# A change to a kernel

A Trainium2 kernel in raw Bass. Each change is traced through the code before it is run; then its result is given, and at the end why.

## The inputs

From the reference program:

~~~python
D_MODEL = 1024
BATCH = 1
SEQ = 256
DEPTH = 2
GRID_W = 64
CTX_LEN = 256
N_MIXERS = 4
N_MOD = 9
BLOCK_Q = 128
ROPE_BASE = 10000.0
EPS = 1e-6
NEG_INF = -1e30
D_FF = 2816
GQA_HEADS = 16
GQA_KV_HEADS = 4
GQA_HEAD_DIM = 64
GQA_WINDOW = 128
DIFF_HEADS = 8
DIFF_HEAD_DIM = 64
HGRN_HEADS = 8
HGRN_KEY_DIM = 128
HGRN_VAL_DIM = D_MODEL // HGRN_HEADS
HGRN_CHUNK = 64
MLA_HEADS = 16
MLA_Q_LORA = 256
MLA_KV_LORA = 256
MLA_NOPE = 64
MLA_ROPE = 32
MLA_V_DIM = 64
RET_HEADS = 4
RET_DK = 128
RET_DV = 128
RET_CHUNK = 128
RET_THETA = 10000.0
DIL_HEADS = 8
DIL_DH = 64
DIL_PATTERNS = ((128, 1), (512, 4), (2048, 16))
DIL_BLOCK = 128
ROPE_THETA = 500000.0
ROT_DIM = DIL_DH // 4
GLA_HEADS = 4
GLA_DK = (D_MODEL // 2) // GLA_HEADS
GLA_DV = D_MODEL // GLA_HEADS
GLA_LOWRANK = 16
GLA_TAU = 16.0
GLA_CHUNK = 64
FFN_HIDDEN = 2816
EVEN_IN = sum(EVEN_SIZES)
EVEN_MIX = RET_HEADS * RET_DV + DIL_HEADS * DIL_DH
GLA_IN = sum(GLA_SIZES)
GLA_MIX = GLA_HEADS * GLA_DV
def setup_inputs(seed=0):
    out = dict(first_inputs(seed))
    for name, value in second_inputs(seed + 1).items():
        if name != "x":
            out[name + "_2"] = value
    return out
def setup_inputs(seed=0):
    import zlib
    import numpy as np
    out = dict(_drawn_inputs(seed))
    spreads = {}
    factors = {'gqa_sinks': 8.0, 'diff_subln_w': 2.794, 'gla_b_a_2': 2.782}
    for name, (base, spread) in spreads.items():
        noise = np.random.default_rng([zlib.crc32(name.encode()), seed]).standard_normal(out[name].shape)
        drawn = base * np.exp(spread * noise) if base else spread * noise
        out[name] = jnp.asarray(drawn.astype(out[name].dtype))
    for name, factor in factors.items():
        out[name] = (out[name] * factor).astype(out[name].dtype)
    return out
~~~

## The kernel

This version passes the check below. Parts that the changes do not touch are left out, as marked.

~~~python
import math
from contextlib import ExitStack
import numpy as np
import concourse.bass as bass
from concourse import mybir
F32 = mybir.dt.float32
F32R = mybir.dt.float32r
U32 = mybir.dt.uint32
ACTF = mybir.ActivationFunctionType
ALU = mybir.AluOpType
AX = mybir.AxisListType
P = 128
S = 256
D = 1024
DT = D // P
# ... lines 16 to 26 left out
H_GLA, GLA_DV, GLA_C, GLA_R = 4, 256, 64, 16
ADA_FIRST = 20
ADA_TILES = NMOD * DT
# ... lines 30 to 53 left out
def constants():
# ... lines 55 to 72 left out
    c["dil_mask"] = np.where(count > 0, np.log(np.maximum(count, 1)) * 8.0, NEG).reshape(2, P, S).transpose(1, 0, 2)
    decay = np.zeros((P, H_RET, 384))
    for h in range(H_RET):
        log_g = np.log(1.0 - 2.0 ** (-5.0 - h))
        m = np.where(dist >= 0, np.exp(log_g * np.maximum(dist, 0)), 0.0).T * 128 ** -0.5
# ... lines 78 to 84 left out
    return {k: np.ascontiguousarray(v.astype(v.dtype if v.dtype == np.uint32 else np.float32)) for k, v in c.items()}
# ... lines 86 to 89 left out
class Gemm:
    def __init__(self, kind, iters, k, t, src, rhs=None, ready=None, dst=None, gate=None, hid0=0, i0=0, ada=None, scale=None):
# ... lines 92 to 95 left out
        self.kind, self.iters, self.k, self.t, self.src, self.rhs, self.ready = kind, iters, k, t, src, rhs, ready
        self.dst, self.gate, self.hid0, self.i0 = dst, gate, hid0, i0
        self.ada = ada
# ... lines 99 to 108 left out
def build(nc, A):
    ctx = ExitStack()
    with ctx:
        def sem(name):
            return ctx.enter_context(nc.semaphore(name))
        def sb(name, shape, dt=F32, stack=ctx):
            return stack.enter_context(nc.sbuf_tensor(name, shape, dt))
        xT = sb("xT", [P, DT, 2 * S])
        XH = sb("XH", [P, DT, 2 * S], F32R)
        XL = sb("XL", [P, DT, 2 * S], F32R)
        raw = sb("raw", [P, 4, DT, P])
        WH = sb("WH", [P, 4, DT, P], F32R)
        WL = sb("WL", [P, 4, DT, P], F32R)
        mods = sb("mods", [P, 2 * ADA_TILES, 2])
        scaleA = sb("scaleA", [P, 2, 3, DT, 2])
# ... lines 124 to 135 stand in the diff
        ident = sb("ident", [P, P])
        sq = sb("sq", [P, 2, 2 * S])
        rstd = sb("rstd", [P, 2 * S])
# ... lines 139 to 144 stand in the diff
        def arena(*specs):
            stack = ExitStack()
# ... lines 147 to 153 stand in the diff
         g_max, g_nm, g_es, g_sum, g_den) = arena(
            ("g_proj", [P, 12, 2 * S], F32), ("g_ks", [P, 2, 2 * S], F32), ("g_vn", [P, 4, KV_GQA, HD], F32),
            ("g_mask", [P, 2, P], F32), ("g_maskr", [P, 2, P], F32R), ("g_identr", [P, P], F32R),
# ... lines 157 to 160 left out
        (d_q, d_kv, d_vn, d_o, d_ss, d_lam, d_lw, d_cos, d_sin, d_rot, d_p, d_pt, d_small) = arena(
# ... lines 162 to 164 left out
        (r_proj, r_vn, r_vm, r_o, l_o, r_mask, r_dmask, r_sm, r_cos, r_sin, r_rot, l_cos, l_sin, l_rot, l_s, l_pt, l_small) = arena(
# ... lines 166 to 169 left out
        (a_proj, a_vn, a_kn, a_o, a_la, a_zm, a_b, a_el, a_st, a_sm, a_sum, a_mask, a_low, a_w2, a_ba, a_vm,
         a_wr, a_wh, a_wl) = arena(
# ... lines 172 to 179 left out
        psum = ctx.enter_context(nc.psum_tensor("bank", [P, 8, 512], F32))
        bank = [psum[:, i, :] for i in range(8)]
        in_loaded = sem("in_loaded")
        x_loaded = sem("x_loaded")
        raw_ready = [sem(f"raw_ready{b}") for b in range(4)]
        ada_in = [sem(f"ada_in{s}") for s in range(2)]
# ... lines 186 to 193 stand in the diff
        csil_ready = sem("csil_ready")
        setup_done = sem("setup_done")
        h_done = sem("h_done")
# ... lines 197 to 217 left out
        gemms = []
        state = {"p0": 0, "e0": 0, "r0": 0, "norms": 0, "hid": 0, "split": 0, "mul": 0, "scaled": 0, "a0": ADA_FIRST // 4}
        steps = []
        def add(g):
# ... lines 222 to 230 left out
            if g.ada is not None:
                state["a0"] += g.iters
            gemms.append(g)
# ... lines 234 to 241 left out
        def norm(t, weight, shift=None, mode="split"):
            n = dict(i=state["norms"], t=t, weight=weight, shift=shift, mode=mode, h0=state["split"],
                     last=gemms[-1] if gemms and gemms[-1].kind == "res" and steps[-1][0] != "norm" else None)
# ... lines 245 to 261 left out
        def ffn(n, t, gate, wg, wu, wd, ada=((KH, None),)):
            ready, hid0, i0 = (lambda k: (n_low, n["h0"] + k + 1)), state["hid"], 0
            for iters, tile in ada:
                def src(i, kind, b, i0=i0):
                    return at((wg, wu)[b % 2], i * 2 + (2 * i0 + b // 2))
# ... lines 267 to 275 left out
        def proj(n, w, iters, t, dst, col0=0, groups=None, side=None):
            src = (lambda i, _, b: at(w, i * 4 + (col0 // P + b))) if groups is None else (
# ... lines 278 to 333 left out
        last = (2 * ADA_TILES - A2) // 4
# ... lines 335 to 416 left out
        def v_groups(m):
# ... lines 418 to 424 left out
            if m == 2:
                for tile0, c0 in ((24, 512), (8, 0)):
                    for t in range(2):
                        out.append(([r_proj[:, tile0 + i, t * P:(t + 1) * P] for i in range(4)],
                                    r_vn[:, t, c0:c0 + 512].rearrange("p (g n) -> p g n", g=4)))
            if m == 3:
                for c0 in (0, 4):
                    for t in range(2):
                        out.append(([a_proj[:, 8 + c0 + i, t * P:(t + 1) * P] for i in range(4)],
                                    a_vn[:, t, c0 * P:c0 * P + 512].rearrange("p (g n) -> p g n", g=4)))
# ... lines 435 to 457 left out
        def rope_from(m, n):
            return gemms[first_proj[1]] if m == 1 and n < 4 else last_proj[m]
# ... lines 460 to 462 left out
            total += 16 * len(consts[m])
            tables_at[m] = total
        turn_before_mix = {0: 2, 1: 5, 2: 8, 3: 11}
# ... lines 466 to 479 stand in the diff
                        if g is gemms[0] and isinstance(i, int) and i == 0 and j < 3:
                            continue
                        if g.p0 > 0 or not isinstance(i, int):
                            sp.wait_ge(split_done, i * g.n + (g.p0 + j - 3))
# ... lines 484 to 490 stand in the diff
                        load(i)
                else:
                    with sp.Fori(1, g.iters) as i:
                        load(i)
# ... lines 495 to 503 stand in the diff
                    if name is None:
                        pool.wait_ge(gs["zero"], 1)
                        pool.dma_start(a_wr[:, :, 0:GLA_R], A["gla_w_low"]).then_inc(tables, 16)
                    else:
                        src = A[name]
                        d = dst[tuple([slice(None)] * len(dst.shape))]
                        pool.dma_start(d, src).then_inc(tables, 16)
            def cosines(m, n):
                src, tile, _, cos, _ = ropes[m][n]
# ... lines 513 to 515 left out
                if n >= 2:
                    pool.wait_ge(roped[m], n - 1)
                nc.gpsimd.tensor_tensor(rope_cos[m][:, n % 2, :].rearrange("p (e n) -> p e n", e=2), src[:, tile:tile + 2, 0:S],
                                        cos[:, :].rearrange("p (o n) -> p o n", o=1).to_broadcast([P, 2, S]),
# ... lines 520 to 526 stand in the diff
                    pool.dma_start(a_rows[:, t % 2, :].rearrange("p (k n) -> p k n", k=DT), at("ada_t", t)).then_inc(ada_in[t % 2], 16)
            def gather_squares(n):
                t = n["t"]
                for k in range(1, DT - 1):
# ... lines 531 to 535 left out
                    nc.gpsimd.tensor_tensor(sq[:, 0, 0:t], sq[:, 0, 0:t], sq[:, 1, 0:t], ALU.add).then_inc(sq_sum, 2 if k == 1 else 1)
            for kind, what in steps:
                if kind == "gemm" and what.norm:
                    gather_squares(what.norm)
                if kind == "gemm" and what.kind == "up" and what.ada is not None:
# ... lines 541 to 544 left out
                    for n in range(len(ropes[what])):
                        cosines(what, n)
            pool.wait_ge(tables, tables_at[3])
        @block.tensor
# ... lines 549 to 569 stand in the diff
                nc.tensor.matmul(o, WH[:, j % 4, k, :], high, start=start, stop=False)
                nc.tensor.matmul(o, WH[:, j % 4, k, :], low, start=False, stop=False)
                return nc.tensor.matmul(o, WL[:, j % 4, k, :], high, start=False, stop=stop)
            def piece(g, i, j, b, first):
# ... lines 574 to 612 left out
            def keep_running(count):
                for _ in range(count):
                    nc.tensor.matmul(bank[7][:, 0:P], ident[:, :], ident[:, :], start=True, stop=True)
# ... lines 616 to 638 left out
            def side(g, what, n):
# ... lines 640 to 642 left out
                elif what == "v":
# ... lines 644 to 656 left out
                    for j, blk in enumerate(blocks):
                        last = nc.tensor.transpose(v_bank(m, n)[:, j * P:(j + 1) * P], blk, ident[:, :])
# ... lines 659 to 676 left out
            def rope_turn(m, n):
                src, tile, rot, _, _ = ropes[m][n]
# ... lines 679 to 686 left out
                nc.tensor.matmul(rope_bank(m, n).rearrange("p (e n) -> p e n", e=2), rot[:, :], src[:, tile:tile + 2, 0:S], start=True,
                                 stop=True).then_inc(rot_done[m], 1)
            def norm_sums(n):
# ... lines 690 to 701 stand in the diff
                pe.wait_ge(res_done, g.r0 + 2)
            seven = {"rope": 0, "v": 0, "pair": 0}
            def free_seven():
# ... lines 705 to 710 left out
            def dil_step(n):
# ... lines 712 to 720 left out
                if 1 <= n <= len(L_JOBS):
# ... lines 722 to 725 left out
                    for c in range(2):
                        last = nc.tensor.transpose(bank[5][:, c * P:(c + 1) * P], l_s[:, s % 4, c * P:(c + 1) * P], ident[:, :])
# ... lines 728 to 741 left out
                if o is not None:
# ... lines 743 to 745 left out
                    for t in range(2):
                        last = nc.tensor.transpose(bank[7][:, t * P:(t + 1) * P], l_o[:, t, o * P:(o + 1) * P], ident[:, :])
                    last.then_inc(l_sem["o_turned"], 1)
            def gqa_scores(s):
# ... lines 750 to 762 left out
                if t < 2:
                    for m in range(2):
                        c0 = P if t == 0 else 0
# ... lines 766 to 908 left out
            def gla_sums():
                pe.wait_ge(gs["la"], 1)
                for h in range(H_GLA):
                    for t in range(2):
                        c0 = (h % 2) * S + t * P
# ... lines 914 to 937 left out
            def gla_out(h):
# ... lines 939 to 944 left out
                for e in range(2):
# ... lines 946 to 949 left out
                    for n in range(1, 4):
                        c0 = e * 256 + n * 64
                        last = nc.tensor.matmul(o[:, c0:c0 + 64], a_st[:, h % 2, n - 1, e * P:(e + 1) * P],
# ... lines 953 to 983 left out
        def _(act):
            count = [0]
            def link(ins):
                count[0] += 1
                ins.then_inc(act_self, 1)
# ... lines 989 to 997 stand in the diff
                if g.p0 + j > 3 or not isinstance(i, int) or i > 0:
                    act.wait_ge(piece_done, q - 3)
                nc.scalar.activation(WH[:, b, 0:g.depth(j), :], raw[:, b, 0:g.depth(j), :], ACTF.Copy).then_inc(h_done, 1)
            def body(g, i, after):
                q = i * g.n + g.p0
                t = g.t
                for j, (kind, b) in enumerate(g.order):
                    if g.kind == "up" and b % 2 == 0 and g.scale:
                        act.wait_ge(act_bank, 2 * (g.e0 + i) + (3 + b // 2))
                        nc.scalar.activation(sg[:, b // 2, 0:t], sg[:, b // 2, S:S + t], ACTF.Silu).then_inc(sg_ready, 1)
                    elif g.kind == "up" and b % 2 == 0:
                        act.wait_ge(piece_done, q + (j + 1))
                        nc.scalar.activation(sg[:, b // 2, 0:t], bank[b][:, 0:t], ACTF.Silu).then_inc(act_bank, 1)
                    if g.kind == "proj" and b % 2 == 0 and not g.scale:
                        act.wait_ge(piece_done, q + (j + 1))
                        nc.scalar.activation(g.dst[:, bass.ds(tile_of(g, i, b), 1), 0:t], bank[b][:, 0:t].rearrange("p (o n) -> p o n", o=1),
                                             ACTF.Copy).then_inc(act_bank, 1)
# ... lines 1015 to 1028 left out
            def side(g, what, n):
                m = g.mix
                if what == "v":
                    act.wait_ge(v_turned[m], n + 1)
                    nc.scalar.activation(v_groups(m)[n][1], v_bank(m, n).rearrange("p (g n) -> p g n", g=4),
                                         ACTF.Copy).then_inc(v_stored[m], 1)
                elif what == "swap":
                    act.wait_ge(kswap, n + 1)
                    nc.scalar.activation(g_ks[:, n, :], bank[6 + n], ACTF.Copy).then_inc(kswap_stored, 1)
                elif what == "softplus":
                    act.wait_ge(gs["znabs"], 2)
                    link(nc.scalar.activation(a_la[:, :, :], a_la[:, :, :], ACTF.Exp))
                    nc.scalar.activation(a_la[:, :, :], a_la[:, :, :], ACTF.Ln, bias=ones_1[:, 0:1]).then_inc(gs["ln"], 1)
# ... lines 1042 to 1048 left out
                elif what == "kturn":
                    for t in range(2):
                        act.wait_ge(gs["kturn"], t + 1)
                        nc.scalar.activation(a_kn[:, t, :], bank[4 + t][:, :], ACTF.Copy).then_inc(gs["kstore"], 1)
# ... lines 1053 to 1061 left out
            def gla_silu(h):
# ... lines 1063 to 1065 left out
                nc.scalar.activation(gate, gate, ACTF.Silu).then_inc(gs["silu"], 1)
            def scaled_high(n, k):
                act.wait_ge(res_done, x_ready(n, k))
                nc.scalar.activation(XH[:, k, S:2 * S], xT[:, k, 0:S], ACTF.Copy, scale=n["weight"](k, 0)).then_inc(n_high, 1)
            def square(n, k):
# ... lines 1071 to 1073 left out
                nc.scalar.activation(sq[:, min(k, 1), 0:t], xT[:, k, 0:t], ACTF.Square).then_inc(sq_ready, 1)
            def hidden(g, i, half):
                f = i * 2 + (2 * g.i0 + half)
                act.wait_ge(dve_bank, 2 * (g.e0 + i) + (3 + half))
                nc.scalar.activation(HH[:, bass.ds(f, 1), 0:g.t], hf[:, half:half + 1, 0:g.t], ACTF.Copy).then_inc(hid_high, 1)
# ... lines 1079 to 1096 left out
            def norm_act(n):
                t = n["t"]
                for k in range(DT if not n["last"] else 0):
                    if k == 0 and n["i"] == 0:
                        act.wait_ge(x_loaded, 16)
# ... lines 1102 to 1105 left out
                    nc.scalar.activation(sq[:, k % 2, 0:t], xT[:, k, 0:t], ACTF.Square).then_inc(sq_ready, 1)
                act.wait_ge(sq_sum, DT * n["i"] + DT)
                nc.scalar.activation(rstd[:, 0:t], bank[6][:, 0:t], ACTF.Sqrt, bias=eps[:, 0:1]).then_inc(n_root, 1)
                if n["mode"] != "split" or n["defer"]:
                    return
# ... lines 1111 to 1119 stand in the diff
                        for half in range(t // S):
                            cs = slice(half * S, half * S + S)
                            last = nc.scalar.activation(XH[:, k, cs], tn[:, k % 2, cs], ACTF.Identity, bias=n["shift"](k, half))
                    else:
                        last = nc.scalar.activation(XH[:, k, 0:t], tn[:, k % 2, 0:t], ACTF.Copy)
# ... lines 1125 to 1130 stand in the diff
                    act.wait_ge(l_sem["turned"], s + 1)
                    if s >= 2:
                        act.wait_ge(l_sem["o_done"], s - 1)
                    nc.scalar.activation(l_pt[:, s % 2, :], bank[5][:, 0:S], ACTF.Copy).then_inc(l_sem["pt"], 1)
                if n < len(L_JOBS):
                    act.wait_ge(l_sem["nm"], n + 1)
                    nc.scalar.activation(l_s[:, n % 4, :], l_s[:, n % 4, :], ACTF.Exp, bias=l_small[:, n, 0:1], scale=HD ** -0.5,
                                         accum_out=l_small[:, n, 2:3]).then_inc(l_sem["exp"], 1)
                o = dil_pair(n - 3)
                if o is not None:
                    act.wait_ge(l_sem["o_turned"], o + 1)
                    nc.scalar.activation(XH[:, 4 + o, 0:S], bank[7][:, 0:S], ACTF.Copy).then_inc(l_sem["o_high"], 1)
            def ret_silu(n):
# ... lines 1144 to 1146 left out
                nc.scalar.activation(gate, gate, ACTF.Silu).then_inc(rs["silu"], 1)
            def mix0():
                n = len(G_JOBS)
                for s in range(n + 4):
                    if s >= 6 and s % 3 == 0:
                        pair_high((s - 6) // 3)
                    if 2 <= s < n + 2:
# ... lines 1154 to 1156 left out
                        nc.scalar.activation(g_pt[:, s % 2, :, :], psum[:, 4:6, :], ACTF.Copy).then_inc(g_sem["pt"], 1)
                    if s < n:
# ... lines 1159 to 1165 left out
                        for m in range(2):
                            for c in range(parts):
                                i = m * parts + c
                                last = nc.scalar.activation(p[:, m, c, :], logits[:, m, c, :], ACTF.Exp, bias=nm[:, i:i + 1],
# ... lines 1170 to 1174 left out
            def pair_high(p):
                act.wait_ge(g_sem["o_done"], 3 * p + 3)
                nc.scalar.activation(XH[:, p, :], bank[6 + p % 2], ACTF.Copy).then_inc(g_sem["x_high"], 1)
            def mix1():
                n = len(D_JOBS)
                for s in range(n + 5):
                    if 2 <= s < n + 2:
# ... lines 1182 to 1184 left out
                        nc.scalar.activation(d_pt[:, s % 2, :], bank[4 + s % 2], ACTF.Copy).then_inc(d_sem["pt"], 1)
# ... lines 1186 to 1204 left out
                nc.scalar.activation(d_ss[:, :], d_ss[:, :], ACTF.Sqrt, scale=1.0 / P, bias=eps[:, 0:1]).then_inc(dif_root, 1)
# ... lines 1206 to 1209 left out
            def mix2():
# ... lines 1211 to 1213 left out
                for s in range(1, H_RET + 3):
# ... lines 1215 to 1222 left out
                    if 2 <= s <= H_RET + 1:
# ... lines 1224 to 1227 left out
                        nc.scalar.activation(tn[:, h % 2, 0:S], bank[6 + h % 2][:, 0:S], ACTF.Sqrt, bias=eps[:, 0:1]).then_inc(rs["root"], 1)
                    if s >= 3:
                        h = s - 3
                        act.wait_ge(rs["on"], h + 1)
                        nc.scalar.activation(XH[:, h, 0:S], r_o[:, h, :], ACTF.Copy).then_inc(rs["high"], 1)
            def mix3():
                gla_silu(3)
                nc.scalar.activation(root_seed[:, :], eps[:, :], ACTF.Sqrt)
                for s in range(1, H_GLA + 3):
# ... lines 1237 to 1242 left out
                    if 2 <= s <= H_GLA + 1:
# ... lines 1244 to 1247 left out
                        nc.scalar.activation(tn[:, h % 2, 0:S], bank[6 + h % 2][:, 0:S], ACTF.Sqrt, bias=eps[:, 0:1]).then_inc(gs["root"], 1)
                    if s >= 3:
                        h = s - 3
                        act.wait_ge(gs["on"], h + 1)
                        nc.scalar.activation(XH[:, 2 * h:2 * h + 2, 0:S], a_o[:, 2 * h:2 * h + 2, :], ACTF.Copy).then_inc(gs["high"], 1)
# ... lines 1253 to 1265 left out
            act.dma_start(A["out"].rearrange("(k p) n -> p k n", p=P), xT[:, :, 0:S]).then_inc(out_done, 16)
            act.wait_ge(out_done, 16)
        @block.vector
        def _(dve):
            count = [0]
            def link(ins):
                count[0] += 1
                ins.then_inc(dve_self, 1)
                dve.wait_ge(dve_self, count[0])
            turns = [0]
            def release():
                turns[0] += 1
                nc.vector.memset(token[:, turns[0]:turns[0] + 1], 0.0).then_inc(arena_free, 1)
# ... lines 1279 to 1284 stand in the diff
            nc.vector.memset(token[:, 0:1], 0.0).then_inc(act_bank, 2)
            nc.vector.memset(a_acc[:, :, :], 0.0).then_inc(ada_sum, 2)
            def low(g, i, j):
                b = j % 4
                dve.wait_ge(h_done, i * g.n + (g.p0 + j + 1))
                d = g.depth(j)
                nc.vector.tensor_tensor(WL[:, b, 0:d, :], raw[:, b, 0:d, :], WH[:, b, 0:d, :].bitcast(F32),
# ... lines 1292 to 1335 stand in the diff
                    dve.wait_ge(ada_out, i + g.a0)
                for half in range(2):
                    dve.wait_ge(ada_sum, i * 8 + (2 * (g.ada - ADA_FIRST + b) + half + 2))
                    nc.vector.tensor_tensor_reduce(out=a_prod[:, :], in0=a_rows[:, b % 2, :], in1=c_all[:, half, :], scale=1.0,
                                                          scalar=0.0, op0=ALU.mult, op1=ALU.add, accum_out=a_acc[:, b, half:half + 1]).then_inc(ada_sum, 1)
            def ada_keep(g, i):
                tile = i * 4 + g.ada
                dve.wait_ge(ada_sum, i * 8 + (2 * (g.ada - ADA_FIRST) + 10))
                bias = cols[:, bass.ds(tile + ab, 4)].rearrange("p (n o) -> p n o", o=1).to_broadcast([P, 4, 2])
                nc.vector.tensor_tensor(mods[:, bass.ds(tile, 4), :], a_acc[:, :, :], bias, ALU.add).then_inc(ada_out, 1)
            def derive(t0, t1):
                dve.wait_ge(ada_out, t1 // 4)
                for l in range(2):
                    for n in range(3):
                        m0 = l * ADA_TILES + 3 * n * DT
                        if t0 < m0 + 2 * DT <= t1:
                            w0 = COL_AT["norm_w"] + (3 * l + n) * DT
                            w = cols[:, w0:w0 + DT].rearrange("p (n o) -> p n o", o=1).to_broadcast([P, DT, 2])
                            link(nc.vector.scalar_tensor_tensor(out=scaleA[:, l, n], in0=mods[:, m0 + DT:m0 + 2 * DT, :], scalar=1.0,
                                                                in1=w, op0=ALU.add, op1=ALU.mult))
                        if t0 < m0 + 3 * DT <= t1:
                            link(nc.vector.tensor_scalar(gates[:, l, n], mods[:, m0 + 2 * DT:m0 + 3 * DT, :],
                                                         1.0 if n == 1 else 0.5, None, ALU.mult))
            dve.wait_ge(in_loaded, 48)
            release()
            def body(g, i, after):
                q, t = i * g.n + g.p0, g.t
                for j, (kind, b) in enumerate(g.order):
                    if g.kind == "up":
                        half = b // 2
                        if b % 2 == 0 and g.scale:
                            dve.wait_ge(piece_done, q + (j + 1))
                            nc.vector.tensor_tensor(sg[:, half, S:S + t], bank[b][:, 0:t], rstd[:, 0:t], ALU.mult).then_inc(act_bank, 1)
                        if b % 2:
# ... lines 1370 to 1375 left out
                            nc.vector.tensor_tensor(hf[:, half, 0:t], sg[:, half, 0:t], bank[b][:, 0:t], ALU.mult).then_inc(dve_bank, 1)
# ... lines 1377 to 1384 left out
                    if g.kind == "res" and (b % 3 == 2 or not g.down):
                        dve.wait_ge(piece_done, q + (j + 1))
                        d = res_tile(g, i, b)
                        src = bank[4 + d_bank(g, b)]
                        if g.scale:
                            src = tn[:, d_bank(g, b), S:2 * S]
# ... lines 1391 to 1446 left out
            def norm_dve(n):
                t, i0 = n["t"], DT * n["i"]
                if n["i"] == 0:
                    dve.wait_ge(x_loaded, 16)
# ... lines 1451 to 1519 left out
            def rope(m, n):
                src, tile, _, _, sin = ropes[m][n]
# ... lines 1522 to 1531 left out
                nc.vector.tensor_tensor(src[:, tile:tile + 2, 0:S], rt, rope_cos[m][:, n % 2, :].rearrange("p (e n) -> p e n", e=2),
                                        ALU.add).then_inc(roped[m], 1)
            def gqa_max(s):
# ... lines 1535 to 1547 left out
                nc.vector.tensor_tensor(g_es[:, s, 0:2 * n].rearrange("p (m t) -> p m t", m=2), nm.rearrange("p (m t) -> p m t", m=2),
                                        sink, ALU.add).then_inc(g_sem["es_in"], 1)
# ... lines 1550 to 1566 left out
            def mix0():
                dve.wait_ge(tables, tables_at[0])
                nc.vector.tensor_copy(g_maskr[:, :, :], g_mask[:, :, :]).then_inc(g_sem["consts"], 1)
                nc.vector.tensor_copy(g_identr[:, :], ident[:, :]).then_inc(g_sem["consts"], 1)
# ... lines 1571 to 1597 left out
            def diff_comb(s):
# ... lines 1599 to 1602 left out
                nc.vector.scalar_tensor_tensor(out=d_p[:, s % 2, 0, :], in0=d_p[:, s % 2, 1, :], scalar=sm[:, 5:6],
                                               in1=d_p[:, s % 2, 0, :], op0=ALU.mult, op1=ALU.add).then_inc(d_sem["comb"], 1)
# ... lines 1605 to 1609 left out
            def mix1():
# ... lines 1611 to 1622 left out
                for i in range(4):
                    o = d_o[:, :, i * 256:i * 256 + 256].rearrange("p t (h n) -> p t h n", h=2)
                    inv = d_ss[:, :].rearrange("p (t h o) -> p t h o", t=2, o=1)[:, :, 2 * i:2 * i + 2, :]
                    nc.vector.tensor_tensor(o, o, inv.to_broadcast([P, 2, 2, P]), ALU.mult).then_inc(dif_scaled, 1)
# ... lines 1627 to 1680 left out
            def gla_bd(_):
# ... lines 1682 to 1684 left out
                nc.vector.tensor_tensor(e3, b3[:, :, GLA_C - 1:GLA_C].to_broadcast([P, 16, GLA_C]), b3, ALU.subtract).then_inc(gs["bd"], 1)
# ... lines 1686 to 1707 left out
            def mix3():
                for s in range(H_GLA + 3):
                    if s < H_GLA:
# ... lines 1711 to 1716 left out
                        for n in range(3):
                            if n == 0:
                                nc.vector.tensor_copy(a_st[:, h % 2, 0, :], gla_kv(h, n)).then_inc(gs["st"], 1)
                            else:
                                dve.wait_ge(gs["st"], 3 * h + n)
                                c0 = n * GLA_C + GLA_C - 1
                                nc.vector.scalar_tensor_tensor(out=a_st[:, h % 2, n, :], in0=a_st[:, h % 2, n - 1, :],
                                                               scalar=a_eb[:, h, c0:c0 + 1], in1=gla_kv(h, n),
                                                               op0=ALU.mult, op1=ALU.add).then_inc(gs["st"], 1)
# ... lines 1726 to 1731 left out
                    if 2 <= s <= H_GLA + 1:
# ... lines 1733 to 1735 left out
                        link(nc.vector.reciprocal(root, root))
                        nc.vector.tensor_tensor(d, d, root.rearrange("p (o n) -> p o n", o=1).to_broadcast([P, 2, S]),
# ... lines 1738 to 1760 left out
_PLAIN = ["gqa_w_in", "gqa_w_out", "diff_w_in", "diff_w_out", "ab_w_in_2", "ab_w_out_2", "gla_w_out_2"]
def tiled(w, k, n=P):
    w = np.asarray(w)
    w = w.reshape(w.shape[0] // (k * P), k, P, w.shape[1] // n, n)
    return np.ascontiguousarray(w.transpose(3, 0, 2, 1, 4).reshape(-1, P, k, n))
def kernel(**inputs):
    import concourse.bacc as bacc
    from concourse.bass_utils import run_bass_kernel_spmd as run
    def col(a):
        return np.asarray(a).reshape(-1, P).T
    arrays = {n: tiled(inputs[n][0], DT) for n in _PLAIN}
    gla_in = np.asarray(inputs["gla_w_in_2"])[0]
    arrays["gla_w_in_2"] = tiled(gla_in[:, 0:3072], DT)
    arrays["gla_w_low"] = np.ascontiguousarray(gla_in[:, 3072:3072 + GLA_R].reshape(DT, P, GLA_R).transpose(1, 0, 2))
    for m in ("gate", "up", "down"):
        parts = [(f"ffn_w_{m}{s}", inputs[f"ffn_w_{m}"][s // 2, s % 2]) for s in range(4)]
        parts += [(f"ffn_{q}_w_{m}_2{l}", inputs[f"ffn_{q}_w_{m}_2"][l]) for q in ("pre", "post") for l in range(2)]
        for name, w in parts:
            if m != "down":
                arrays[name] = tiled(w, DT)
            else:
# ... lines 1782 to 1789 stand in the diff
    arrays["xT"] = np.ascontiguousarray(np.concatenate([np.asarray(inputs["x"])[0].T, np.asarray(inputs["ctx"])[0].T], 1))
    packed = {"norm_w": col(inputs["norm_w"]), "final_norm_w": col(inputs["final_norm_w"]), "ada_b": col(inputs["ada_b"]),
              "pre2": col(inputs["ffn_pre_norm_2"]), "mix2": col(inputs["mix_norm_2"]), "post2": col(inputs["ffn_post_norm_2"]),
              "final2": col(inputs["final_norm_2"]), "subln": col(inputs["diff_subln_w"]),
              "sinks": np.broadcast_to(np.asarray(inputs["gqa_sinks"]).reshape(1, -1), (P, H_GQA))}
    arrays["cols"] = np.ascontiguousarray(np.concatenate([packed[n] for n in COLS], 1))
    arrays["c_cols"] = np.ascontiguousarray(np.stack([col(inputs["c"]), col(inputs["c_ctx"])], 2))
    arrays["diff_lambda"] = np.ascontiguousarray(np.asarray(inputs["diff_lambda"])[0].T)
    arrays["gla_w_a2_2"] = np.ascontiguousarray(np.asarray(inputs["gla_w_a2_2"])[0])
    arrays["gla_b_a_2"] = np.ascontiguousarray(np.asarray(inputs["gla_b_a_2"]))
    arrays.update(constants())
    nc = bacc.Bacc("TRN2", target_bir_lowering=False, num_devices=1, dynamic_dma_scratch_size=2048)
    A = {n: nc.dram_tensor(f"in_{n}", a.shape, mybir.dt.from_np(a.dtype), kind="ExternalInput").ap() for n, a in arrays.items()}
    A["out"] = nc.dram_tensor("out_T", (D, S), F32, kind="ExternalOutput").ap()
    build(nc, A)
    r = run(nc, [{f"in_{n}": a for n, a in arrays.items()}], core_ids=[0])
    return np.ascontiguousarray(r.results[0]["out_T"].T).reshape(1, S, D)
~~~

## The check

Each version is built for the chip and then run in the instruction-level simulator with its race detector on. The run must end, and the outputs must be finite and agree with the reference within bounds. A version can fail by a data race, a semaphore race, a deadlock, NaN or inf, wrong values, a read of memory that it has not written, or a refusal by the build. The simulator fills memory that was never written with NaN and refuses most reads of bytes that still belong to an earlier tile. The race detector takes semaphore waits and drains, with what follows from them, as order. Queue order serves between TensorE's matmuls and transposes, except in the row-tile case below; on another engine it does not order a compute instruction's write after an earlier compute instruction's read, whatever the distance. It also counts as data races, when nothing orders them, two engines on one PSUM bank and 32-partition quadrant, reads included; two matmuls from different row tiles of one tiling mode into one bank and quadrant; and two Pool instructions in which different Q7 cores both read or both write the same 16 partitions, the cores being counted from each operand's start partition. A wait on an engine's compute instruction covers its earlier compute instructions. Most reads of SBUF or PSUM bytes last written under another tensor's name are refused, padding included.

## Change 1, to the kernel above

~~~diff
--- before.py
+++ after.py
@@ -124,12 +124,11 @@
         gates = sb("gates", [P, 2, 3, DT, 2])
         halves = sb("halves", [P, 2, DT])
         cols = sb("cols", [P, N_COLS])
-        csil = sb("csil", [P, DT, 2])
         c_all = sb("c_all", [P, 2, D])
         a_rows = sb("a_rows", [P, 2, D])
         a_prod = sb("a_prod", [P, D], mybir.dt.bfloat16)
         a_acc = sb("a_acc", [P, 4, 2])
-        f_acc = sb("f_acc", [P, 12, 2])
+        f_acc = sb("f_acc", [P, 4, 2])
         ones_d = sb("ones_d", [P, P])
         ones_e = sb("ones_e", [P, P])
         ones_1 = sb("ones_1", [P, P])
@@ -139,6 +138,8 @@
         tn = sb("tn", [P, 2, 2 * S])
         sg = sb("sg", [P, 2, 2 * S])
         hf = tn
+        csil = sg[:, 1, 0:S].rearrange("p (k m) -> p k m", k=DT)
+        c_raw = sg[:, 1, S:S + 2 * DT].rearrange("p (k m) -> p k m", k=DT)
         eps = sb("eps", [P, 1])
         token = sb("token", [P, 16])
         root_seed = sb("root_seed", [P, 1])
@@ -147,7 +148,7 @@
             got = [sb(n, s, d, stack) for n, s, d in specs]
             stack.close()
             return got
-        f_nat, f_t = arena(("f_nat", [P, 2, DT, 512], F32), ("f_t", [P, 12, D], F32))
+        f_nat, f_t = arena(("f_nat", [P, DT, 2 * D], F32), ("f_t", [P, 4, D], F32))
         HH, HL = arena(("HH", [P, FT, 2 * S], F32R), ("HL", [P, FT, 2 * S], F32R))
         rope_t = lambda n: [(f"{n}_cos", [P, S], F32), (f"{n}_sin", [P, S], F32), (f"{n}_rot", [P, P], F32)]
         (g_proj, g_ks, g_vn, g_mask, g_maskr, g_identr, g_swap, g_rt, g_rc, g_nsink, g_cos, g_sin, g_rot, g_p, g_pt,
@@ -186,8 +187,7 @@
         ada_sum = sem("ada_sum")
         call_loaded = sem("call_loaded")
         call_ready = sem("call_ready")
-        f_in = [sem(f"f_in{c}") for c in range(6)]
-        F_IN = [(0, 32), (1, 32), (2, 64), (2, 64), (3, 64), (3, 64), (4, 32), (5, 32)]
+        f_in = [sem(f"f_in{k}") for k in range(DT)]
         f_gates_in = sem("f_gates_in")
         f_rows, f_copied, f_dot = sem("f_rows"), sem("f_copied"), sem("f_dot")
         ada_out = sem("ada_out")
@@ -466,14 +466,11 @@
         block = ctx.enter_context(nc.Block())
         @block.sync
         def _(sp):
-            sp.dma_start(c_all[:, :, :], A["c_all"]).then_inc(call_loaded, 16)
-            for c in range(8):
-                sp.dma_start(f_t[:, c, :], A["ada_f"][c]).then_inc(f_in[F_IN[c][0]], 16)
-                k = 2 * (c % 4)
-                sp.dma_start(f_nat[:, c // 4, k:k + 2, :], A["ada_n"][c // 4, :, k:k + 2, :]).then_inc(f_in[F_IN[c][0]], 16)
-                if c == 3:
-                    for j in range(3):
-                        sp.dma_start(raw[:, j, :, :], gemms[0].src(0, "w", j)).then_inc(raw_ready[j], 16)
+            sp.dma_start(xT[:, :, :], A["xT"].rearrange("(k p) n -> p k n", p=P)).then_inc(x_loaded, 16)
+            for k in range(DT):
+                sp.dma_start(f_nat[:, k, :], A["ada_n"][k]).then_inc(f_in[k], 16)
+                if 3 <= k < 6:
+                    sp.dma_start(raw[:, k - 3, :, :], gemms[0].src(0, "w", k - 3)).then_inc(raw_ready[k - 3], 16)
             for g in gemms:
                 def load(i):
                     for j, (kind, b) in enumerate(g.order):
@@ -484,7 +481,8 @@
                         sp.dma_start(raw[:, j % 4, 0:g.depth(j), :], g.src(i, kind, b)).then_inc(raw_ready[j % 4], 16)
                 load(0)
                 if g is gemms[0]:
-                    for c in range(8, 12):
+                    sp.dma_start(c_all[:, :, :], A["c_all"]).then_inc(call_loaded, 16)
+                    for c in range(4):
                         sp.dma_start(f_t[:, c, :], A["ada_f"][c]).then_inc(f_gates_in, 16)
                 if g.side:
                     for i in range(1, g.iters):
@@ -495,9 +493,8 @@
         @block.gpsimd
         def _(pool):
             pool.dma_start(cols[:, :], A["cols"]).then_inc(in_loaded, 16)
-            pool.dma_start(csil[:, :, :], A["c_cols"]).then_inc(in_loaded, 16)
+            pool.dma_start(c_raw[:, :, :], A["c_cols"]).then_inc(in_loaded, 16)
             pool.dma_start(ident[:, :], A["ident"]).then_inc(in_loaded, 16)
-            pool.dma_start(xT[:, :, :], A["xT"].rearrange("(k p) n -> p k n", p=P)).then_inc(x_loaded, 16)
             def load_tables(m):
                 pool.wait_ge(arena_free, turn_before_mix[m])
                 for dst, name in consts[m]:
@@ -520,7 +517,7 @@
                                         ALU.mult).then_inc(cos_done[m], 1)
             def ada_load(g):
                 if g is gemms[0]:
-                    pool.wait_ge(f_rows, 2)
+                    pool.wait_ge(f_rows, 1)
                 for t in range(g.ada - ADA_FIRST, g.ada - ADA_FIRST + 4 * g.iters):
                     if t > 1:
                         pool.wait_ge(ada_sum, 2 * t)
@@ -549,21 +546,18 @@
         def _(pe):
             pe.wait_ge(setup_done, 1)
             pe.wait_ge(csil_ready, 1)
-            def first_chunks(c0, c1):
-                for c in range(c0, c1):
-                    pe.wait_ge(f_in[F_IN[c][0]], F_IN[c][1])
-                    for k in range(2 * (c % 4), 2 * (c % 4) + 2):
-                        last = nc.tensor.matmul(bank[7 - 2 * (c // 4)][0:2, :], csil[:, k, :], f_nat[:, c // 4, k, :],
-                                                start=k == 0, stop=k == DT - 1)
-                    if c % 4 == 3:
-                        last.then_inc(f_rows, 1)
+            def first_chunk(k):
+                pe.wait_ge(f_in[k], 16)
+                for c in range(4):
+                    last = nc.tensor.matmul(bank[7][32 * c:32 * c + 32, :], csil[:, k, :], f_nat[:, k, c * 512:(c + 1) * 512],
+                                            start=k == 0, stop=k == DT - 1)
+                if k == DT - 1:
+                    last.then_inc(f_rows, 1)
             def first_turns():
-                for h in range(2):
-                    pe.wait_ge(f_copied, h + 1)
-                    for c in range(4):
-                        last = nc.tensor.matmul(bank[4][:, 8 * h + 2 * c:8 * h + 2 * c + 2], sg[0:2, h, c * P:(c + 1) * P], ident[0:2, 0:2],
-                                                start=h == 0 and c == 0, stop=h == 1 and c == 3)
-                    last.then_inc(f_rows, 1)
+                pe.wait_ge(f_copied, 1)
+                for q in range(4):
+                    last = nc.tensor.transpose(bank[4][:, q * P:(q + 1) * P], sg[:, 0, q * P:(q + 1) * P], ident[:, :])
+                last.then_inc(f_rows, 1)
             def three(g, j, b, k, start, stop):
                 high, low = g.rhs(k + (DT * (b % 3) if g.down else 0), g.t)
                 o = (bank[4 + (b // 3 if g.down else b) % 2] if g.kind == "res" else bank[b])[:, 0:g.t]
@@ -690,12 +684,12 @@
                 if n["last"]:
                     return
                 for k in range(DT):
-                    if n["i"] == 0 and k % 4 == 0:
-                        first_chunks(k // 2, k // 2 + 2)
                     square_sum(n, k)
-                if n["i"] == 0:
-                    first_chunks(4, 8)
-                    first_turns()
+                    if k == 3:
+                        first_chunk(0)
+                for k in range(1, DT):
+                    first_chunk(k)
+                first_turns()
             def banks_free(g):
                 pe.wait_ge(act_bank, 2 * (g.e0 + g.iters) + 2)
                 pe.wait_ge(dve_bank, 2 * (g.e0 + g.iters) + 2)
@@ -989,9 +983,7 @@
                 act.wait_ge(act_self, count[0])
             act.wait_ge(in_loaded, 48)
             act.wait_ge(setup_done, 1)
-            nc.scalar.activation(csil[:, :, :], csil[:, :, :], ACTF.Silu).then_inc(csil_ready, 1)
-            act.wait_ge(call_loaded, 16)
-            nc.scalar.activation(c_all[:, :, :], c_all[:, :, :], ACTF.Silu).then_inc(call_ready, 1)
+            nc.scalar.activation(csil[:, :, 0:2], c_raw[:, :, :], ACTF.Silu).then_inc(csil_ready, 1)
             def high(g, i, j):
                 q, b = i * g.n + (g.p0 + j), j % 4
                 act.wait_ge(raw_ready[b], i * (4 * g.n) + (g.p0 // 4 + j // 4 + 1) * 16)
@@ -1111,9 +1103,8 @@
                 if n["i"] == 0:
                     for b in range(3):
                         high(gemms[0], 0, b)
-                    for h in range(2):
-                        act.wait_ge(f_rows, h + 1)
-                        nc.scalar.activation(sg[0:2, h, :], bank[7 - 2 * h][0:2, :], ACTF.Copy).then_inc(f_copied, 1)
+                    act.wait_ge(f_rows, 1)
+                    nc.scalar.activation(sg[:, 0, :], bank[7], ACTF.Copy).then_inc(f_copied, 1)
                 for k in range(DT):
                     act.wait_ge(n_mul, n["mul0"] + k + 1)
                     if n["shift"]:
@@ -1125,6 +1116,9 @@
                     last.then_inc(n_high, 1)
                     if n["i"] == 0 and k == 3:
                         high(gemms[0], 0, 3)
+                if n["i"] == 0:
+                    act.wait_ge(call_loaded, 16)
+                    nc.scalar.activation(c_all[:, :, :], c_all[:, :, :], ACTF.Silu).then_inc(call_ready, 1)
             def dil_step(n):
                 if 1 <= n <= len(L_JOBS):
                     s = n - 1
@@ -1279,6 +1273,7 @@
             nc.vector.memset(ones_d[:, :], 1.0 / D)
             nc.vector.memset(ones_1[:, :], 1.0)
             nc.vector.memset(eps[:, :], EPS).then_inc(hid_low, 2)
+            nc.vector.memset(csil[:, :, :], 0.0)
             nc.vector.memset(ones_e[:, :], 1.0 / P).then_inc(setup_done, 1)
             nc.vector.memset(halves[:, 0, :], 0.5).then_inc(dve_bank, 2)
             nc.vector.memset(halves[:, 1, :], 1.0).then_inc(res_done, 2)
@@ -1292,44 +1287,33 @@
                                         ALU.subtract).then_inc(split_done, 1)
             ab = COL_AT["ada_b"]
             def first_dot(c):
-                if c < 8:
-                    dve.wait_ge(f_in[F_IN[c][0]], F_IN[c][1])
-                else:
-                    dve.wait_ge(f_gates_in, 64)
                 for half in range(2):
                     if c or half:
                         dve.wait_ge(f_dot, 2 * c + half)
                     nc.vector.tensor_tensor_reduce(out=a_prod[:, :], in0=f_t[:, c, :], in1=c_all[:, half, :], scale=1.0, scalar=0.0,
                                                    op0=ALU.mult, op1=ALU.add, accum_out=f_acc[:, c, half:half + 1]).then_inc(f_dot, 1)
-            def first_keep(c0, n):
-                dve.wait_ge(f_dot, 2 * (c0 + n))
-                bias = cols[:, ab + 8 + c0:ab + 8 + c0 + n].rearrange("p (n o) -> p n o", o=1).to_broadcast([P, n, 2])
-                nc.vector.tensor_tensor(mods[:, 8 + c0:8 + c0 + n, :], f_acc[:, c0:c0 + n, :], bias, ALU.add).then_inc(ada_out, n // 4)
             def first():
-                dve.wait_ge(call_ready, 1)
-                for c in range(6):
-                    first_dot(c)
                 dve.wait_ge(n_root, 1)
                 link(nc.vector.reciprocal(rstd[:, :], rstd[:, :]))
                 for b in range(3):
                     low(gemms[0], 0, b)
-                for c in range(6, 8):
-                    first_dot(c)
-                first_keep(0, 8)
-                dve.wait_ge(ada_out, 2)
+                dve.wait_ge(f_rows, 2)
+                bias = cols[:, ab:ab + 16].rearrange("p (c q o) -> p q c o", q=4, o=1).to_broadcast([P, 4, 4, 2])
+                link(nc.vector.tensor_tensor(mods[:, 0:16, :].rearrange("p (c q) h -> p q c h", q=4),
+                                             bank[4].rearrange("p (q c m) -> p q c m", q=4, c=4)[:, :, :, 0:2], bias, ALU.add))
                 w0 = COL_AT["norm_w"]
                 w = cols[:, w0:w0 + DT].rearrange("p (n o) -> p n o", o=1).to_broadcast([P, DT, 2])
                 link(nc.vector.scalar_tensor_tensor(out=scaleA[:, 0, 0], in0=mods[:, DT:2 * DT, :], scalar=1.0,
                                                     in1=w, op0=ALU.add, op1=ALU.mult))
-                dve.wait_ge(f_rows, 4)
-                bias = cols[:, ab:ab + 8].rearrange("p (n o) -> p n o", o=1).to_broadcast([P, 8, 2])
-                link(nc.vector.tensor_tensor(mods[:, 0:8, :], bank[4][:, 0:16].rearrange("p (n o) -> p n o", o=2), bias,
-                                             ALU.add))
-                nc.vector.memset(token[:, 15:16], 0.0).then_inc(ada_out, 2)
+                nc.vector.memset(token[:, 15:16], 0.0).then_inc(ada_out, 4)
             def first_gates():
-                for c in range(8, 12):
+                dve.wait_ge(call_ready, 1)
+                dve.wait_ge(f_gates_in, 64)
+                for c in range(4):
                     first_dot(c)
-                first_keep(8, 4)
+                dve.wait_ge(f_dot, 8)
+                bias = cols[:, ab + 16:ab + 20].rearrange("p (n o) -> p n o", o=1).to_broadcast([P, 4, 2])
+                nc.vector.tensor_tensor(mods[:, 16:20, :], f_acc[:, :, :], bias, ALU.add).then_inc(ada_out, 1)
             def ada_dot(g, i, b):
                 dve.wait_ge(ada_in[b % 2], i * 32 + ((g.ada - ADA_FIRST) // 2 + b // 2 + 1) * 16)
                 if b == 0:
@@ -1782,8 +1766,8 @@
                 for part, k in enumerate(DOWN_K):
                     arrays[f"{name}{part}"] = tiled(np.asarray(w)[part * D:part * D + k * P], k)
     ada = np.concatenate([np.asarray(inputs["ada_w"])[0], np.asarray(inputs["ada_w"])[1]], 1)
-    arrays["ada_n"] = tiled(ada[:, 0:D], DT, 512)
-    arrays["ada_f"] = np.ascontiguousarray(ada[:, D:ADA_FIRST * P].T.reshape(12, P, D))
+    arrays["ada_n"] = np.ascontiguousarray(ada[:, 0:2 * D].reshape(DT, P, 2 * D))
+    arrays["ada_f"] = np.ascontiguousarray(ada[:, 2 * D:ADA_FIRST * P].T.reshape(4, P, D))
     arrays["ada_t"] = np.ascontiguousarray(ada[:, ADA_FIRST * P:].T.reshape(-1, P, DT, P))
     both = np.stack([np.asarray(inputs["c"]).reshape(-1), np.asarray(inputs["c_ctx"]).reshape(-1)])
     arrays["c_all"] = np.ascontiguousarray(np.broadcast_to(both, (P, 2, D)))
~~~

### Trace

1. The hunks in order.
- `csil` leaves SBUF as its own tensor; `f_acc` shrinks to [P, 4, 2].
- `csil` becomes the view `sg[:, 1, 0:256]` as [P, 8, 32]; `c_raw` is `sg[:, 1, 256:272]` as [P, 8, 2].
- Arena: `f_nat` [P, 8, 2048], `f_t` [P, 4, 1024].
- `f_in` becomes 8 semaphores; `F_IN` goes.
- SP: `xT` load first, 8 `f_nat` loads, `raw` 0..2 at k = 3, 4, 5.
- SP: `c_all` and four `f_t` loads follow `load(0)` of `gemms[0]`.
- Pool: `c_cols` goes to `c_raw`; `xT` load removed; `ada_load` waits `f_rows` 1.
- PE: `first_chunk` writes bank 7 in four partition slices; `first_turns` transposes into bank 4.
- PE `norm_sums`: new order, the `n["i"] == 0` guards gone.
- ACT: Silu from `c_raw` to `csil`; one copy of bank 7; Silu of `c_all` moved to the end of `norm_act`.
- DVE: memset of `csil`; `first`, `first_gates` rewritten; `ada_out` increments 4 and 1.
- Host: `ada_n` [8, 128, 2048], `ada_f` [4, 128, 1024].

2. Space. The first arena grows from 32768 + 49152 = 81920 bytes to 65536 + 16384 = 81920 bytes per partition, so it is unchanged. Permanent tensors shrink by `csil` and `f_acc`.

3. Who writes `csil` and `c_raw`? DVE memsets columns 0:256 of `sg[:, 1]`; the next instruction, the `ones_e` memset, increments `setup_done`, and a wait on it covers earlier DVE instructions. ACT has `act.wait_ge(setup_done, 1)` and `act.wait_ge(in_loaded, 48)` before the Silu. The `c_raw` DMA writes columns 256:272, disjoint from the memset. PE waits `setup_done` and `csil_ready` before reading. All bytes are written under the name `sg`. Later writes to `sg[:, 1]` by the up gemm follow `piece_done`, a PE increment issued after the `first_chunk` matmuls, which also follow the Silu that read `c_raw`.

4. Legality of `first_chunk`. lhsT `csil[:, k, :]` is K = 128, M = 32; rhs is [128, 512]; output is partitions 32c..32c+31 of bank 7, one bank. The Trainium skill, page "TensorE: Matmul & The Clock Gate", allows column tiles at 0/32/64/96, taken from the output's start partition; its note on a quadrant-3 bug concerns the `xbus_sel` table, while its measured 4×4 packing uses all four column groups. All four are column tiles of one row tile, so the row-tile rule is not triggered.

5. Do the four `start=k == 0` matmuls clear one another? The Trainium skill, page "PSUM — Partial Sum Buffer", says a first matmul clears bits only in the quadrants it writes. At k = 0, c = 0..3 each clear and write their own quadrant. At k = 4 and k = 7 each adds where its bits are set. Rows 2..31 of each quadrant hold zeros from the memset columns, so all 128 × 512 values are written. At `k == 3` of the norm loop, chunk 0 falls between `square_sum` calls; ACT reads the sums from `bank[6]`, a different bank from 7, and `square_sum` itself is left out.

6. The removed guards. Could `first_chunk` run for a later norm? `if n["last"]: return` precedes it. `last` is set when the previous gemm is "res" and the previous step is not a norm. The step list is left out. In `norm_act` the printed `if k == 0 and n["i"] == 0` suggests nothing decisive, and `steps[-1][0] != "norm"` shows that two norms in a row are foreseen, such as `final_norm_w` followed by `pre2`. For such a norm `last` is None if `norm_sums` is called for it. Then PE would run `first_chunk` again: the `f_in` waits pass, and it reads `f_nat`, whose arena bytes by then were written as `HH` or a mixer tensor. The passing code needed `n["i"] == 0` only if such a norm exists or once existed. Whether a norm appends a "norm" step and whether the final norm goes through `norm()` is in lines left out; the printed lines do not decide it.

7. Semaphore `f_rows`. Value 1 after chunk 7, value 2 after the transposes. ACT waits 1, copies bank 7 to `sg[:, 0, :]`, increments `f_copied`; PE waits `f_copied` 1; DVE waits 2; Pool waits 1. The second increment comes from the same engine, as before. No cycle: ACT reaches the copy after Sqrt and `high` 0..2, which need `raw_ready` 0..2, issued by SP without waits. PE's chunks need only `f_in[k]` = 16, one DMA each.

8. Values. Bank 7 partition 32c + h, column 128q + p holds ada column 512c + 128q + p, tile 4c + q. Transpose q puts it at bank 4 partition p, column 128q + 32c + h. The view "p (q c m)" with m = 32 reads exactly that; `mods` "(c q)" and the bias "(c q o)" index tile 4c + q. For c = 2, q = 1: tile 9, column 128 + 64 + h = 192 + h. Each operand has three free dims and one PSUM input. Four fp32 transposes into one bank accumulate nothing. Tiles 16..19 come from ada columns 2048:2560, matched by `cols[:, ab + 16:ab + 20]`.

9. `ada_out`. Old total 2 + 2 + 1 = 5; new 4 + 1 = 5 = `ADA_FIRST // 4`. The wait in `ada_dot` for 5 can only be met after `first_gates`. The `link` calls order `mods` before `scaleA`.

10. Bank reuse. Bank 4 is read by DVE after `f_rows` 2, before the first `n_mul`, which gates `XH` and so the gemms. Bank 7 is read by ACT before `f_copied`, which PE waits on. `keep_running` writes bank 7; its call sites are left out, and the passing code held an open group in bank 7 over the same stretch only up to chunk 3.

11. The moved `c_all` and `f_t` loads. SP issues them after `load(0)`, whose waits on `split_done` need `low` 0..2 in `first`, which no longer waits `call_ready`. `load(0)` has j = 3 waiting `split_done` 0 and, for longer orders, later values up to `g.n - 4`. ACT waits `call_loaded` at the end of `norm_act`, before the gemm body. If `g.n` is 4, SP is not held. If larger, j = 7 would wait `split_done` 4, met by `high(gemms[0], 0, 3)` and its `low`. For an up gemm b runs 0..3, which gives four pieces. `first_gates` waits `call_ready` 1 and `f_gates_in` 64, all four DMAs. `ada_dot` reads `c_all` after `ada_out` 5, which follows `call_ready`. The `f_t` bytes 65536..81920 overlap `HL`; previously `f_t[:, 8:12]` sat at the same bytes and was loaded at the same point, and its reads precede later DVE `dve_bank` increments.

12. `xT` on SP keeps `x_loaded` 16; same dtype, so no cast.

13. Weighing. No printed line yields a certain fault. The open point is step 6: a second norm with `last` None would read stale arena bytes in `first_chunk`. The riskiest new access is the four-quadrant accumulation in bank 7 and its copy, closed by `act.wait_ge(f_rows, 1)` and `pe.wait_ge(f_copied, 1)`. On the printed lines the version is expected to pass.

Verdict before the run: it passes the check (chance of passing: 62 in 100).

### Result

The version read memory that it had not written, or went out of bounds.

~~~text
RuntimeError: Attempt to read data for sbuf tensor f_nat (id: 33) accessed memory that's potentially conflicting with
  - HH (line 115, 
~~~

## Trying a fix

Step 6 found this fault: `f_nat` in the message is read by `first_chunk` in a later norm, when `HH` holds those arena bytes. The message is cut after `line 115,`. The repair must restrict both `first_chunk` calls and `first_turns` to norm 0.

~~~diff
--- before.py
+++ after.py
@@ -686,9 +686,10 @@
                 for k in range(DT):
                     square_sum(n, k)
-                    if k == 3:
+                    if n["i"] == 0 and k == 3:
                         first_chunk(0)
-                for k in range(1, DT):
-                    first_chunk(k)
-                first_turns()
+                if n["i"] == 0:
+                    for k in range(1, DT):
+                        first_chunk(k)
+                    first_turns()
             def banks_free(g):
                 pe.wait_ge(act_bank, 2 * (g.e0 + g.iters) + 2)
~~~

With both guards the only reads of `f_nat` come in norm 0, before any write of `HH`, and `f_rows` ends at 2 as ACT, DVE and Pool expect. No buffer or count changes. What could still show is a fault that the first one hid in a part left out, such as a `keep_running` call inside the bank 7 group or the place of `first_gates` against `call_ready`. A pass is likely. Chance of passing: 85 in 100.

The patched version passed the check.

The run confirms that confining chunks 0..7 and `first_turns` to norm 0 removes the refused read. It was not run on a chip, and no run tested either guard alone. This cures the fault: it adds no wait and gives up no part of the change, whose one-time use of `f_nat` is restored. The printed code shows no other place to mend. That `HH` is written before the next norm without a `last` rested on left-out lines.

## Why change 1 failed

The check's rule decides the case: most reads of bytes last written under another tensor's name are refused, and the matmul's read of `f_nat` was. Before the change, two `n["i"] == 0` tests in `norm_sums` kept PE's reads of `f_nat` in norm 0; `if n["last"]: return` alone does not.

On a chip (not run), the repeat would write garbage into banks 7 and 4 behind waits that are already met. Whether either bank is live at that point depends on lines left out, so harm is unsettled.

The trace in hindsight. Step 6 described the exact failure, then left it open with "the printed lines do not decide it", and step 13 named it the open point but still forecast a pass. It assumed the removed guards might be leftovers ("exists or once existed").

The printed code pointed the other way. `norm_act` loops over `range(DT if not n["last"] else 0)` and still tests `n["i"] == 0` inside that loop, which matters only if a later norm has no `last`. Step 6 said of it that it "suggests nothing decisive". The clause `steps[-1][0] != "norm"` provides for such a norm, and `packed` holds `final_norm_w` and `pre2`. The `if n["i"] == 0:` blocks that the change kept and added on ACT are no such evidence, since `norm_act` has no printed return on `last`: norms with a `last` may reach them too, depending on `mode` and on `defer`, which is set in lines left out. The loop test and the clause together made a stale read the likelier forecast.

Step 7's `f_rows` values 1 and 2 hold for one pass only; a second pass would reach 3 and 4. The patched version makes that one pass. The byte, index and `ada_out` counts in steps 2, 8 and 9 recount correctly. Step 11 is wrong about the waits of `load(0)`: the wait on `split_done` stands under `if g.p0 > 0 or not isinstance(i, int):`, and `state` starts with `p0` at 0, so `load(0)` of `gemms[0]` likely makes no such wait; its conclusion that SP is not held stands.

To carry over. When a change removes a first-time guard such as `n["i"] == 0` from a function called once per step, list every call that gets past the remaining early return, and check whether the one-time buffers read there share arena space that later tensors have written. The same guard surviving in another engine's version of the step, behind the same early-exit condition, is evidence that such a call exists.
